# A change to a kernel

A Trainium2 kernel in raw Bass. Each change is traced through the code before it is run; then its result is given, and at the end why.

## The inputs

From the reference program:

~~~python
D_MODEL = 1024
BATCH = 1
SEQ = 1024
DEPTH = 1
DEC_BATCH = 8
DEC_SEQ = 8
PAST_LEN = 1024
PAGE_SIZE = 128
D_MIX = D_MODEL
H_DIFF = 4
QK_HEAD_DIM = D_MIX // 16
V_HEAD_DIM = 2 * QK_HEAD_DIM
DIFF_WIDTH = H_DIFF * V_HEAD_DIM
A_GROUPS = 4
A_WIDTH = D_MIX - DIFF_WIDTH
A_GROUP_DIM = A_WIDTH // A_GROUPS
CHUNK = 128
Q_COLS = H_DIFF * 2 * QK_HEAD_DIM
K_COLS = Q_COLS
V_COLS = DIFF_WIDTH
IN_COLS = Q_COLS + K_COLS + V_COLS + 2 * A_WIDTH
D_FF = 11 * D_MODEL // 4
CONV_W = 3
REL_BUCKETS = 32
REL_MAX_EXACT = REL_BUCKETS // 2
REL_MAX_DIST = 128
Q_BLOCK = 128
NORM_EPS = 1e-6
SUBLN_EPS = 1e-5
NEG_INF = -1e30
kernel_name = "hymba_diffattn_chunkmlp_convffn_step"
_drawn_inputs = setup_inputs
def setup_inputs(seed: int = 0) -> dict:
    key = jax.random.key(seed)
    ks = jax.random.split(key, 32)
    f = jnp.float32
    n_pages = PAST_LEN // PAGE_SIZE
    n_pool = (DEC_BATCH * n_pages * 5) // 4
    def nrm(k, shape, scale=1.0):
        return jax.random.normal(k, shape, f) * scale
    def gain(k, shape):
        return 1.0 + 0.05 * jax.random.normal(k, shape, f)
    page_table = jax.random.permutation(ks[5], n_pool)[:DEC_BATCH * n_pages]
    page_table = page_table.reshape(DEC_BATCH, n_pages).astype(jnp.int32)
    return {
        "x_prompt": nrm(ks[0], (BATCH, SEQ, D_MODEL)),
        "x_sample": nrm(ks[1], (DEC_BATCH, DEC_SEQ, D_MODEL)),
        "cache_k": nrm(ks[2], (DEPTH, n_pool, PAGE_SIZE, H_DIFF, 2 * QK_HEAD_DIM)),
        "cache_v": nrm(ks[3], (DEPTH, n_pool, PAGE_SIZE, H_DIFF, V_HEAD_DIM)),
        "state_conv": nrm(ks[4], (DEPTH, DEC_BATCH, CONV_W - 1, 2 * D_FF)),
        "page_table": page_table,
        "rel_bias": nrm(ks[6], (REL_BUCKETS, H_DIFF), 0.5),
        "norm_mix_pre": gain(ks[7], (DEPTH, D_MODEL)),
        "norm_mix_post": gain(ks[8], (DEPTH, D_MODEL)),
        "norm_ffn_pre": gain(ks[9], (DEPTH, D_MODEL)),
        "norm_ffn_post": gain(ks[10], (DEPTH, D_MODEL)),
        "w_in": nrm(ks[11], (DEPTH, D_MODEL, IN_COLS), D_MODEL ** -0.5),
        "lambda_q1": nrm(ks[12], (DEPTH, QK_HEAD_DIM), 0.1),
        "lambda_k1": nrm(ks[13], (DEPTH, QK_HEAD_DIM), 0.1),
        "lambda_q2": nrm(ks[14], (DEPTH, QK_HEAD_DIM), 0.1),
        "lambda_k2": nrm(ks[15], (DEPTH, QK_HEAD_DIM), 0.1),
        "subln_gain": gain(ks[16], (DEPTH, V_HEAD_DIM)),
        "sgu_ln_gain": gain(ks[17], (DEPTH, A_WIDTH)),
        "sgu_ln_bias": nrm(ks[18], (DEPTH, A_WIDTH), 0.02),
        "w_spatial": nrm(ks[19], (DEPTH, A_GROUPS, CHUNK, CHUNK), CHUNK ** -0.5),
        "b_spatial": 1.0 + nrm(ks[20], (DEPTH, A_GROUPS, CHUNK), 0.02),
        "w_out": nrm(ks[21], (DEPTH, D_MIX, D_MODEL), D_MIX ** -0.5),
        "w_up": nrm(ks[22], (DEPTH, D_MODEL, 2 * D_FF), D_MODEL ** -0.5),
        "conv_w": nrm(ks[23], (DEPTH, CONV_W, 2 * D_FF), CONV_W ** -0.5),
        "conv_b": nrm(ks[24], (DEPTH, 2 * D_FF), 0.02),
        "w_down": nrm(ks[25], (DEPTH, D_FF, D_MODEL), D_FF ** -0.5),
    }
def setup_inputs(seed=0):
    import zlib
    import numpy as np
    out = dict(_drawn_inputs(seed))
    spreads = {}
    factors = {'lambda_q2': 64.0,
     'sgu_ln_bias': 2.993,
     'b_spatial': 15.268,
     'conv_b': 3.468,
     'lambda_q1': 4.275,
     'subln_gain': 5.384}
    for name, (base, spread) in spreads.items():
        noise = np.random.default_rng([zlib.crc32(name.encode()), seed]).standard_normal(out[name].shape)
        drawn = base * np.exp(spread * noise) if base else spread * noise
        out[name] = __import__('jax').numpy.asarray(drawn.astype(out[name].dtype))
    for name, factor in factors.items():
        out[name] = (out[name] * factor).astype(out[name].dtype)
    return out
~~~

## The kernel

This version passes the check below. Parts that the changes do not touch are left out, as marked.

~~~python
import math
from contextlib import ExitStack
import numpy as np
import concourse.bass as bass
from concourse import mybir
ALU = mybir.AluOpType
ACT = mybir.ActivationFunctionType
AX = mybir.AxisListType
F32 = mybir.dt.float32
F32R = mybir.dt.float32r
I32 = mybir.dt.int32
P = 128
D = 1024
KD = D // P
SEQ = 1024
QB = SEQ // P
NB, DS = 8, 8
NS = NB * DS
NTOK = NS + SEQ
CW = 364
NPAD = 3 * CW
STEPS = SEQ // P + 1
H, DH, DV = 4, 64, 128
# ... lines 24 to 26 left out
AW = 512
# ... lines 28 to 46 left out
def bucket_lines():
    dist = 2 * P - 1 - np.arange(LINE)
    table = np.zeros((BUCKETS + 1, LINE), np.float32)
    for x, d in enumerate(dist):
# ... lines 51 to 63 left out
def build(nc, x_prompt, x_sample, cache_k, cache_v, state_conv, page_table, rel_bias,
# ... lines 65 to 72 left out
def _program(ctx, nc, x_prompt, x_sample, cache_k, cache_v, state_conv, page_table, rel_bias,
# ... lines 74 to 79 left out
    def at(name, offset, shape, dt=F32):
        return nc.alloc_sbuf_tensor_at(name, shape, dt, offset=BASE + offset)
    class Region:
        def __init__(self, start, end):
            self.at, self.end = start, end
        def put(self, name, shape, dt=F32):
            t = at(name, self.at, shape, dt)
            self.at += (int(np.prod(shape[1:])) * 4 + 31) // 32 * 32
            assert self.at <= self.end, (name, self.at, self.end)
            return t
    TOP = 212800
    ACT_BYTES = KD * NPAD * 4
    act_hi = at("act_hi", 0, [P, KD, NPAD], F32R)
    act_lo = at("act_lo", ACT_BYTES, [P, KD, NPAD], F32R)
    keep = Region(2 * ACT_BYTES, 2 * ACT_BYTES + 14000)
    ident = keep.put("ident", [P, P])
    far_min = keep.put("far_min", [P, 4, 2])
    pages = keep.put("pages", [1, NB * NPAGE], I32)
    keep.put("spare", [P, P - 8 - NB * NPAGE])
    gain = keep.put("gain", [P, D])
    sub_gain = keep.put("sub_gain", [P, DV])
    small = keep.put("small", [P, 256])
# ... lines 102 to 121 left out
    stat = keep.put("stat", [P, 128])
# ... lines 123 to 128 left out
    smp_nmax = stat[:, 60:64]
    smp_sum = stat[:, 64:68]
    smp_recip = stat[:, 68:72]
    smp_coef = stat[:, 72:76]
    s_ssq = stat[:, 80:88]
    s_mean = stat[:, 88:96]
    s_rstd = stat[:, 96:104]
    ssq2 = small[:, 180:189]
    rstd2 = small[:, 190:199]
    mean_sq2 = small[:, 200:209]
    ssq3 = small[:, 210:219]
    rstd3 = small[:, 220:229]
    mean_sq3 = small[:, 230:239]
    SCRATCH = keep.at
    scratch = keep.put("scratch", [P, 512])
# ... lines 144 to 151 stand in the diff
    proj = Region(R0, TOP)
    qT = proj.put("qT", [P, H, NTOK])
    kT = proj.put("kT", [P, H, NTOK])
    R1 = proj.at
# ... lines 156 to 161 stand in the diff
    w_hi = proj.put("w_hi", [P, 2, KD, GC], F32R)
    w_lo = proj.put("w_lo", [P, 2, KD, GC], F32R)
    norm = Region(R0, R1)
    x_in = norm.put("x_in", [P, 3, D])
    x_nrm = norm.put("x_nrm", [P, 2, D])
    junk = norm.put("junk", [P, D])
    ws_nat = norm.put("ws_nat", [P, AG, P])
    ws_bd = norm.put("ws_bd", [NS, AG, NS])
    gate = Region(proj.at, TOP)
    wsT = gate.put("wsT", [P, AG, P])
    wbT = gate.put("wbT", [NS, AG, NS])
    bs = gate.put("bs", [P, AG, P])
    bs_smp = gate.put("bs_smp", [P, AG, NB, DS])
    ln_g = gate.put("ln_g", [P, AW])
    ln_b = gate.put("ln_b", [P, AW])
    g_sum = gate.put("g_sum", [P, 2, AG, P])
    k_rows = gate.put("k_rows", [P, 2, AW])
    early = Region(R1, R2)
    rel_sb = early.put("rel_sb", [BUCKETS, H])
    rel_rep = early.put("rel_rep", [P, H, P])
    lines_sb = early.put("lines_sb", [P, LINE])
    line_out = early.put("line_out", [P, H, LINE])
    lam_in = early.put("lam_in", [P, 4, DH])
    lam_prod = early.put("lam_prod", [P, 2, DH])
    toeplitz = nc.dram_tensor("toeplitz", [H, P, LINE], F32)
    res = at("res", 0, [P, KD, NPAD])
    lo_place = Region(ACT_BYTES, 2 * ACT_BYTES)
    kt_a, kt_b, kt_mid = (lo_place.put(n, [P, 2, 4, 2, H, 32]) for n in ("kt_a", "kt_b", "kt_mid"))
    prob0 = lo_place.put("prob0", [P, 2, SEQ])
    s_prob0_late = lo_place.put("s_prob0_late", [P, 512])
    s_prob0 = at("s_prob0", 2 * ACT_BYTES + 1024, [P, 512])
    BIAS = TOP - 3 * H * 2 * P * 4
    bias = Region(BIAS, TOP)
    qp = bias.put("qp", [P, NB, H, 32])
    bias_sb = bias.put("bias_sb", [P, H, 4 * P])
    vpage0 = at("vpage0", R1, [P, NPAGE, 512])
    att = Region(R2, BIAS)
    kt_first = att.put("kt_first", [P, 2, 4, 2, H, 32])
    prob1 = att.put("prob1", [P, SEQ])
    AT_SB = att.at
    at_sb = att.put("at_sb", [P, 2, SEQ])
    o_nrm = att.put("o_nrm", [P, QB, DV])
    V1 = att.at
    vpage1 = att.put("vpage1", [P, NPAGE, 512])
    s_at = att.put("s_at", [P, NPAGE, NS])
    c_mat = att.put("c_mat", [P, 3, NS])
    own = att.put("own", [P, NB // 2, NS])
# ... lines 209 to 215 stand in the diff
    HEAD = NTOK * 4
    wo_place = [R0 + 4 * D * k for k in range(3)] + [R0 + H * HEAD + 4 * D * k for k in range(3)] + [R0 + 12 * D, R0 + H * HEAD + 12 * D]
    wo_raw = [at(f"wo_raw{k}", a, [P, D]) for k, a in enumerate(wo_place)]
    wo_lo = [at(f"wo_lo{k}", a, [P, D], F32R) for k, a in enumerate(wo_place)]
    gain_post = at("gain_post", BIAS + 4 * D, [P, D])
    gain2 = at("gain2", BIAS + 8 * D, [P, D])
    assert 12 * D <= 3 * HEAD and 16 * D <= H * HEAD
    prj = Region(R2 - STEPS * AW * 4, V1)
    wo_hi = prj.put("wo_hi", [P, KD, D], F32R)
    x_res = prj.put("x_res", [P, 2, D])
    prj = Region(R1, R2 - STEPS * AW * 4)
    y_nrm = prj.put("y_nrm", [P, 2, D])
    x_mid = prj.put("x_mid", [P, 2, D])
    s_sq = at("s_sq", S_SQ, [P, 512])
    prj = Region(V1, BIAS + 4 * D)
    x2_nrm = prj.put("x2_nrm", [P, 2, D])
    junk2 = prj.put("junk2", [P, D])
    KEEP_STATES = prj.at
# ... lines 234 to 236 left out
    conv_place = Region(prj.at, TOP)
    ffn = Region(R0, KEEP_STATES)
# ... lines 239 to 246 left out
    WU_AT = R2 - STEPS * AW * 4
# ... lines 248 to 252 left out
    h_sb = [ffn.put("h_gate", [P, NPAD]), at("h_up", SCRATCH, [P, NPAD])]
    g_hi = ffn.put("g_hi", [P, 2, NS + NTOK], F32R)
    g_lo = ffn.put("g_lo", [P, 2, SEQ], F32R)
    RAW_END = conv_place.at
    conv = conv_place.put("conv", [P, 2, NTOK])
    cp_nat = at("cp_nat", RAW_END + 4 * NTOK, [2 * JF, 2, P])
    G_HI, G_LO = 4 * (NS + NTOK), 4 * SEQ
    g2_hi = [at("g2_hi0", RAW_END - G_HI - G_LO, [P, NS + NTOK], F32R), at("g2_hi1", 0, [P, NS + NTOK], F32R)]
    g2_lo = [at("g2_lo0", RAW_END - G_LO, [P, SEQ], F32R), at("g2_lo1", G_HI, [P, SEQ], F32R)]
    wd2_hi = [at(f"wd2_hi{e}", WU_AT + 4 * D * e, [P, D], F32R) for e in range(2)]
    wd2_lo = [at(f"wd2_lo{e}", WU_AT + 4 * D * (2 + e), [P, D], F32R) for e in range(2)]
    PS = ctx.enter_context(nc.psum_tensor("PS", [P, 8, 512], F32))
    def sem(name):
        return ctx.enter_context(nc.semaphore(name))
# ... lines 267 to 271 left out
    slot_loaded = [sem(f"slot_loaded{i}") for i in range(3)]
# ... lines 273 to 285 left out
    job_ready = sem("job_ready")
# ... lines 287 to 301 left out
    gate_mul = sem("gate_mul")
    gated_kept = sem("gated_kept")
    sgu_stored = sem("sgu_stored")
# ... lines 305 to 320 left out
    turn_ready = sem("turn_ready")
# ... lines 322 to 335 left out
    GROUPS = [("va", 0), ("va", 1), ("u", 0), ("u", 1), ("k", 0), ("k", 1), ("q", 0), ("q", 1), ("v", 0), ("v", 1)]
    W_COL = {"va": AC, "u": UC, "k": KC, "q": QC, "v": VC}
    CHUNKS = [slice(CW * c, CW * (c + 1)) for c in range(3)]
    KEPT = [slice(CW * c, min(CW * (c + 1), NTOK)) for c in range(3)]
# ... lines 340 to 342 left out
    for g, (kind, half) in enumerate(GROUPS):
# ... lines 344 to 369 left out
    first_of = {}
    for n, job in enumerate(jobs):
        first_of.setdefault(job[1], n)
    last_k_took = max(took[n][1] for n, job in enumerate(jobs) if job[0] == "k")
    last_gate = max(n for n, job in enumerate(jobs) if job[0] == "gate")
    n_u_done = max(took[n][1] for n, job in enumerate(jobs) if job[0] == "u")
    NSTEP = H * QB
    OB = 4
    def width(i):
        return i % QB + 1 if i // QB < H - 1 else QB - i % QB
    def turns(i):
        return (width(i) + 3) // 4
    def turns_before(i):
        return sum(turns(j) for j in range(i))
# ... lines 384 to 395 left out
    JOINED = (QB, 2 * QB)
    PARTED = (4, QB + 4, 2 * QB + 4)
    def bank_user(i, b):
        return last_user(i - 1 if i - 1 in JOINED else i, b)
    def late_exponent(i):
        return i % 4 == 3 and i < 2 * QB + 4
    def wides_before(i):
        return sum(wide_step(j) for j in range(i))
    def score_from(i):
        return P if width(i) == 5 or i - 1 in JOINED else 512 if second_bank(i) else 0
    def score_cols(i, m):
        return PS[:, 2 * m:2 * m + 2, :].rearrange("p a b -> p (a b)")[:, score_from(i):score_from(i) + P * width(i)]
    def out_bank(i):
        return {NSTEP - 2: 1, NSTEP - 1: 2}.get(i, 6)
# ... lines 410 to 416 stand in the diff
    at_taken = sem("at_taken")
    sqk_ready = sem("sqk_ready")
    qp_ready = sem("qp_ready")
    pv_zero = sem("pv_zero")
    oscore_ready = sem("oscore_ready")
    own_biased = sem("own_biased")
    omax_ready = sem("omax_ready")
    oprob_ready = sem("oprob_ready")
    orows_ready = sem("orows_ready")
    oscaled_ready = sem("oscaled_ready")
    oturn_ready = sem("oturn_ready")
    wo_loaded = [sem(f"wo_loaded{i}") for i in range(2)]
    sscore_ready = sem("sscore_ready")
    smax_ready = sem("smax_ready")
# ... lines 431 to 440 left out
    ahead_ready = sem("ahead_ready")
# ... lines 442 to 489 left out
    cs_kept = sem("cs_kept")
    cs_stored = sem("cs_stored")
    fout_ready = sem("fout_ready")
    y_stored = sem("y_stored")
    OUT_BASE = 16 * len(GROUPS)
    UP_BASE = OUT_BASE
    def unit(u):
        return u // 4, u // 2 % 2, u % 2
    def page_index(u, p):
        pr, c, b2 = unit(u)
        return NPAGE * (2 * pr + b2) + 4 * c + p
    SMP_BANK, AT_BANK, PV_BANK, OWN_BANK = 7, 1, 3, 6
    OWN_AT = 2 * DV
    SMP_STEP = [9, 17, 28]
# ... lines 504 to 517 stand in the diff
            ring.append(("out", (i - 7) // OB))
            ring_taken.append((ot_taken, (i - 7) // OB + 1))
        if i >= 1:
            for t in range(turns_before(i - 1), turns_before(i)):
                ring.append(("turn", t))
                ring_taken.append((at_taken, t + 1))
    TILES = [7, 6, 5, 4, 3, 2, 1, 0, 8]
    WO_SPLIT = [3, 5, 4, 2, 1, 6, 7, 0]
    FIRST_K = [5, 4, 3, 2, 1, 6, 7, 0]
    PIECES = [slice(4, 6), slice(0, 4), slice(6, KD)]
    PIECE_OF = [1, 1, 1, 1, 0, 0, 2, 2]
    def ready_split(t, piece=0):
        return piece + 1 if t == 0 else t + 3
    LAST_TURNS = {("turn", turns_before(NSTEP - 2)): 1, ("turn", turns_before(NSTEP - 1)): 0}
    def ring_bank(kind, n):
        return LAST_TURNS.get((kind, n), 4 + ring.index((kind, n)) % 2)
# ... lines 534 to 544 left out
    x_next, next_gained = at("x_next", ACT_BYTES, [P, D]), at("next_gained", ACT_BYTES + 4 * D, [P, D])
# ... lines 546 to 562 left out
    def load_smp_bias(eng):
        eng.wait_ge(line_stored, 16)
        eng.wait_ge(const_ready, 5)
        for b2 in range(2):
            for h in range(H):
                for m in range(2):
                    r = 32 * h + 16 * b2 + 8 * m
                    base = h * P * LINE + P - 1
                    eng.dma_start(smp_bias[r:r + 8, 0:P], bass.AP(toeplitz, base, [[LINE - 1, 8], [1, P]])).then_inc(sbias_loaded, 16)
                    c = P + DS * (6 + b2)
                    eng.dma_start(smp_bias[r:r + 8, c:c + DS],
                                  bass.AP(toeplitz, base + P, [[LINE - 1, 8], [1, DS]])).then_inc(sbias_loaded, 16)
    def state_rows(states, q, n):
        return states[0].rearrange("b r (j c) -> j (b r) c", c=P)[8 * q:8 * q + n]
    def load_w(sp, p):
        kind, half = GROUPS[p // 2]
# ... lines 579 to 581 left out
    def act_split_w(act, g, halves=(0, 1)):
        for p in [2 * g + a for a in halves]:
            act.wait_ge(w_loaded[p % 2], 16 * (p // 2 + 1))
            if g >= 2:
                act.wait_ge(job_ready, first_of[g - 1])
# ... lines 587 to 594 left out
    def _(sp):
        for s in range(STEPS):
            if s >= 3:
                sp.wait_ge(nrm_ready, s - 2)
            sp.dma_start(x_in[0:rows(s), s % 3, :], x_tiles[s]).then_inc(slot_loaded[s % 3], 16)
# ... lines 600 to 604 left out
            if s == 2:
                sp.dma_start(pages[:], page_table.rearrange("b n -> (b n)").rearrange("(a n) -> a n", a=1)).then_inc(setup_loaded, 16)
                for i, lam in enumerate((lambda_q1, lambda_q2, lambda_k1, lambda_k2)):
                    sp.dma_start(lam_in[:, i, :], lam[0:1, :].to_broadcast([P, DH])).then_inc(setup_loaded, 16)
                sp.dma_start(sub_gain[:], subln_gain[0:1, :].to_broadcast([P, DV])).then_inc(setup_loaded, 16)
            if s == 4:
                for p in range(2, 4):
                    sp.wait_ge(w_lo_ready, p - 1)
                    load_w(sp, p)
            if s == 5:
                sp.dma_start(ws_nat[:], w_spatial[0].rearrange("g t s -> t g s")).then_inc(gate_loaded, 16)
                sp.wait_ge(const_ready, 6)
                for b in range(NB):
                    o = slice(DS * b, DS * (b + 1))
                    sp.dma_start(ws_bd[o, :, o], w_spatial[0, :, 0:DS, 0:DS].rearrange("g t s -> t g s")).then_inc(gate_loaded, 16)
                sp.dma_start(bs[:], b_spatial[0:1].to_broadcast([P, AG, P])).then_inc(gate_loaded, 16)
                sp.dma_start(ln_g[:], sgu_ln_gain[0:1, :].to_broadcast([P, AW])).then_inc(gate_loaded, 16)
                sp.dma_start(ln_b[:], sgu_ln_bias[0:1, :].to_broadcast([P, AW])).then_inc(gate_loaded, 16)
# ... lines 623 to 636 stand in the diff
            load_w(sp, p)
            if p % 2 == 1 and p // 2 - 2 < len(PAIR_SETS):
                for n in PAIR_SETS[p // 2 - 2]:
                    load_pair(n)
        load_smp_bias(sp)
        sp.dma_start(select_sb[:], select[:, :]).then_inc(sel_loaded, 16)
        sp.dma_start(gain_col, subln_gain.rearrange("a d -> d a")).then_inc(sel_loaded, 16)
        sp.wait_ge(gate_mul, STEPS)
        for i in range(2):
            sp.wait_ge(krow_stored[i], 16 * ((STEPS + 1 - i) // 2))
# ... lines 647 to 655 stand in the diff
                dst = kt[u][32 * j:32 * j + 32].rearrange("a n i p h t -> a (n i) (p h t)")
                sp.dma_start(dst, src).then_inc(kt_loaded[kt_place(u)], 16)
        def load_values(b):
            if b >= 2:
# ... lines 660 to 665 stand in the diff
        def load_w_out(ks):
# ... lines 667 to 674 stand in the diff
            if half == 1:
# ... lines 676 to 682 stand in the diff
            load_values(2 * pr)
            load_keys(4 * pr + 4)
            load_values(2 * pr + 1)
            load_keys(4 * pr + 5)
        sp.wait_ge(score_ready, 2 * QB * (H - 1))
        load_w_out(range(3))
        load_keys(2 * NB - 2)
        load_w_out(range(3, 6))
        load_keys(2 * NB - 1)
        load_values(NB - 2)
        sp.wait_ge(score_ready, 2 * NSTEP)
        load_w_out(range(6, KD))
        load_values(NB - 1)
        sp.wait_ge(nmax_ready, 2 * NSTEP)
        sp.dma_start(gain_post[:], norm_mix_post[0:1, :].to_broadcast([P, D])).then_inc(gain_loaded, 16)
# ... lines 698 to 728 left out
        def load_ffn(i, first, last):
            for t in range(2 if first else 0, 4):
                sp.wait_ge(wu_lo_ready, 4 * i + t - 1)
                c0 = (t % 2) * FF + P * (t // 2) + 2 * P * i
                src = w_up[0, :, bass.ds(c0, P)].rearrange("(k p) c -> p k c", p=P)
                sp.dma_start(wu_raw[:, t % 2], src).then_inc(w_loaded[t % 2], 16)
            for e in range(2):
                if not first:
                    sp.wait_ge(wd_lo_ready, 2 * i + e - 1)
                sp.dma_start(wd_raw[:, e, :], w_down[0, bass.ds(2 * P * i + P * e, P), :]).then_inc(wd_loaded[e], 16)
# ... lines 739 to 749 left out
        for j, q in enumerate(STATES_FIRST):
# ... lines 751 to 753 left out
        for j, q in enumerate(STATES_LAST):
# ... lines 755 to 764 left out
    def _(act):
        def take_job(n):
            kind, g, half, f, c = jobs[n]
            act.wait_ge(job_ready, n + 1)
            if kind == "va":
                nc.scalar.activation(va[0:rows(c), c, GC * half:GC * half + GC], PS[0:rows(c), bank_of[n], 0:GC],
                                     ACT.Gelu_apprx_tanh).then_inc(act_took, 1)
            elif kind == "u":
                act.wait_ge(line_stored, 16)
                act.wait_ge(lam_step, 3)
                w = KEPT[c].stop - KEPT[c].start
                nc.scalar.activation(uT[:, 2 * half + f, KEPT[c]], PS[:, bank_of[n], 0:w],
                                     ACT.Gelu_apprx_tanh).then_inc(act_took, 1)
            else:
                if c >= 2:
                    act.wait_ge(krow_stored[c % 2], 16 * (c // 2))
                nc.scalar.copy(k_rows[0:rows(c), c % 2, :], PS[0:rows(c), bank_of[n], :]).then_inc(act_took, 1)
                act.wait_ge(act_took, took[n][1])
                act.dma_start(k_out[c], k_rows[0:rows(c), c % 2, :]).then_inc(krow_stored[c % 2], 16)
# ... lines 784 to 790 stand in the diff
                src = PS[:, (2 * s + h) % 4, :].rearrange("p (k t) -> p k t", k=4)[:, :, 0:rows(s)]
                nc.scalar.copy(act_hi[:, 4 * h:4 * h + 4, cols(s)], src).then_inc(xt_hi_ready, 1)
        act.dma_start(rel_sb[:], rel_bias[:, :]).then_inc(line_loaded, 16)
        act.wait_ge(const_ready, 1)
        act.dma_start(lines_sb[0:BUCKETS + 1, :], lines[:, :]).then_inc(line_loaded, 16)
        act.wait_ge(const_ready, 4)
        nc.scalar.activation(stat[:, 104:105], neg_half, ACT.Square)
        for s in range(STEPS):
            act.wait_ge(slot_loaded[s % 3], 16 * (s // 3 + 1))
            if s >= 1:
                act.wait_ge(ssq_ready, s)
            nc.scalar.activation(junk[0:rows(s), :], x_in[0:rows(s), s % 3, :], ACT.Square,
                                 accum_out=ssq[0:rows(s), s:s + 1]).then_inc(ssq_ready, 1)
            if s >= 2:
                xt_hi(s - 1)
# ... lines 806 to 813 left out
                act_split_w(act, 1)
            if s == 4:
                act.wait_ge(line_taken, H)
                act.dma_start(bass.AP(toeplitz, 0, [[LINE, P], [P * LINE, H], [1, LINE]]), line_out[:]).then_inc(line_stored, 16)
        xt_hi(STEPS - 1)
        act.wait_ge(ws_turned, 1)
        nc.scalar.copy(wsT[:], PS[:, 2, :].rearrange("p (g t) -> p g t", g=AG)).then_inc(ws_taken, 1)
        act.wait_ge(ws_turned, 2)
        nc.scalar.copy(wbT[:], PS[0:NS, 3, 0:AG * NS].rearrange("p (g t) -> p g t", g=AG)).then_inc(ws_taken, 1)
        for n in range(STEPS - 3, STEPS):
            take_job(n)
        split = 1
        for n, (kind, g, half, f, c) in enumerate(jobs):
            if g > split - 1 and g + 1 < len(GROUPS) and g + 1 > split:
                split = g + 1
# ... lines 829 to 838 stand in the diff
        nc.scalar.activation(lam_exp, lam_sum, ACT.Exp).then_inc(lam_exp_ready, 1)
        def exponent(i, m):
            act.wait_ge(nmax_ready, 2 * i + m + 1)
            if m == 0 and i >= 2:
                act.wait_ge(turn_ready, turns_before(i - 1))
            if m == 1 and i >= 1:
                act.wait_ge(mix_ready, i)
            w = P * width(i)
            dst = prob0[:, i % 2, 0:w] if m == 0 else prob1[:, 0:w]
            nc.scalar.activation(dst, score_cols(i, m), ACT.Exp, scale=-1.0, bias=nmax[:, i % 4, m:m + 1],
                                 accum_out=prob_sum[:, i % 4, m:m + 1]).then_inc(prob_ready, 1)
        def take_turned(i):
            for t in range(turns(i)):
                at_turn = turns_before(i) + t
                act.wait_ge(turn_ready, at_turn + 1)
# ... lines 854 to 892 left out
        def split_ahead(t, piece=0):
            if t == 0 and piece == 0:
                act.wait_ge(gated_kept, AG)
                act.wait_ge(sscore_ready, 2 * (2 * NB - 2) + 2)
                act.wait_ge(turn_ready, turns_before(NSTEP - 3))
            if t == 0 and piece == 1:
                act.wait_ge(sscore_ready, 4 * NB)
# ... lines 900 to 915 left out
        def split_w_out(k):
# ... lines 917 to 921 left out
            elif k < 6:
                act.wait_ge(sscore_ready, 2)
# ... lines 924 to 927 left out
        act.wait_ge(job_ready, len(jobs))
        exponent(0, 0)
        exponent(0, 1)
        for i in range(NSTEP):
# ... lines 932 to 955 left out
            if i in SMP_STEP:
                smp_take(SMP_STEP.index(i))
# ... lines 958 to 1089 left out
        for j, q in enumerate(STATES_FIRST):
# ... lines 1091 to 1099 left out
        for t, pos in enumerate(NORM_POS[:STEPS - 1]):
# ... lines 1101 to 1111 left out
        for p, (bank, cs) in enumerate(LAST_PIECES):
# ... lines 1113 to 1115 left out
        for j, q in enumerate(STATES_LAST):
# ... lines 1117 to 1121 left out
        for p, (bank, cs) in enumerate(LAST_PIECES):
# ... lines 1123 to 1126 left out
    def _(pool):
# ... lines 1128 to 1137 left out
        def root(src, dst, i, n, scale, eps, done_sem):
            nc.gpsimd.tensor_scalar(mean_sq[0:n, i:i + 1], src, scale, eps, ALU.mult, ALU.add).then_inc(pool_step, 1)
            own_step(pool, pool_step)
            nc.gpsimd.tensor_tensor(dst, mean_sq[0:n, i:i + 1], neg_half[0:n], ALU.pow).then_inc(done_sem, 1)
# ... lines 1142 to 1148 left out
        for i, w in enumerate((wsT, wbT)):
# ... lines 1150 to 1162 left out
        pool.dma_start(sgu_v_sample[0].rearrange("b t c -> (b t) c"), va[0:NS, STEPS - 1, :]).then_inc(sgu_stored, 16)
        pool.wait_ge(sgu_stored, 16)
        pool.wait_ge(gate_mul, STEPS)
# ... lines 1166 to 1169 left out
        pool.wait_ge(job_ready, len(jobs))
# ... lines 1171 to 1180 left out
        pool.wait_ge(sscore_ready, 4 * NB)
        pool.wait_ge(turn_ready, turns_before(NSTEP))
        nc.gpsimd.memset(act_lo[:, :, NTOK:].bitcast(F32), 0.0).then_inc(pad_zero, 1)
        def root2(src, mean, dst, t, src_sem, n, done_sem):
# ... lines 1185 to 1188 left out
            nc.gpsimd.tensor_tensor(dst[0:r, c], mean[0:r, c], neg_half[0:r], ALU.pow).then_inc(done_sem, 1)
# ... lines 1190 to 1201 left out
        def ffn_pool(i, first, last):
# ... lines 1203 to 1206 left out
            nc.gpsimd.tensor_copy(cwi[:], cw[:, :, :, bass.ds(2 * i, 2)]).then_inc(cwi_ready, 1)
            for half in range(2):
                nc.gpsimd.tensor_copy(hsw[:, half, :, :, 0:2], stT[:, bass.ds(JF * half + 2 * i, 2)]).then_inc(hsp_ready, 1)
# ... lines 1210 to 1212 left out
        def keep_states(i):
            for half in range(2):
                nc.gpsimd.tensor_copy(stT[:, bass.ds(JF * half + 2 * i, 2)], hsw[:, half, :, :, DS:]).then_inc(cs_kept, 1)
                nc.gpsimd.tensor_copy(cpT[:, bass.ds(JF * half + 2 * i, 2)], cpw[:, half]).then_inc(cs_kept, 1)
# ... lines 1217 to 1225 left out
        for t, pos in enumerate(NORM_POS[:STEPS - 1]):
# ... lines 1227 to 1243 left out
    def _(dve):
        def bias_tables():
# ... lines 1246 to 1248 left out
            for h in range(H):
# ... lines 1250 to 1287 left out
                dve_split_w(dve, 0, (1,))
            if s == 1:
                take_line(2)
            if s == 2:
                take_line(3)
                lam_tables()
            if s == 8:
                dve_split_w(dve, 1)
        xt_lo(STEPS - 1)
        split = 1
        def layer_stats(s):
            r = rows(s)
            dve.wait_ge(act_took, STEPS + s + 1)
            nc.vector.bn_stats(ln_stats[0:r, 8 * s:8 * s + 6], va[0:r, s, :]).then_inc(dve_step, 1)
            own_step(dve, dve_step)
# ... lines 1303 to 1313 stand in the diff
            dve.wait_ge(ln_rstd_ready, s + 1)
            nc.vector.tensor_scalar(va[0:r, s, :], va[0:r, s, :], ln_mv[0:r, s, 0:1], ln_rstd[0:r, s:s + 1],
                                    ALU.subtract, ALU.mult).then_inc(vc_ready, 1)
        def far_max(i, m):
            dve.wait_ge(first_ready, 2 * wides_before(i) + m + 1)
            nc.vector.tensor_reduce(far_min[:, i % 4, m:m + 1], score_cols(i, m)[:, 0:edge(i)], AX.X, ALU.min).then_inc(far_ready, 1)
        def near_max(i, m):
            h, w = i // QB, P * width(i)
            dve.wait_ge(score_ready, 2 * (i + 1 if i in JOINED else i) + m + 1)
            if wide_step(i):
                dve.wait_ge(far_ready, 2 * wides_before(i) + m + 1)
            c = edge(i) if wide_step(i) else 0
            near = score_cols(i, m)[:, c:w]
            nc.vector.tensor_tensor_reduce(near, near, bias_sb[:, h, 4 * P - (w - c):4 * P], 1.0,
                                           far_min[:, i % 4, m:m + 1] if wide_step(i) else -NEG, ALU.add, ALU.min,
# ... lines 1329 to 1347 left out
        def place_queries():
            dve.wait_ge(qp_zero, 1)
            dve.wait_ge(sqk_ready, 2)
            for b2 in range(2):
                for m in range(2):
                    d = slice(DH * m, DH * m + DH)
                    dst = qp[d].rearrange("p (r b) h c -> p r b h c", b=2)[:, :, b2, :, 16 * b2 + DS * m:16 * b2 + DS * m + DS]
                    src = sq[d].rearrange("p h (r b q) -> p r b h q", b=2, q=DS)[:, :, b2]
                    nc.vector.tensor_copy(dst, src).then_inc(qp_ready, 1)
# ... lines 1357 to 1366 left out
        def smp_softmax(pr, c):
            dve.wait_ge(sscore_ready, 8 * pr + 4 * c + 4)
# ... lines 1369 to 1421 left out
        def split_w_out(k):
            dve.wait_ge(wo_hi_ready, WO_SPLIT.index(k) + 1)
# ... lines 1424 to 1427 left out
            dve.wait_ge(lam_step, 4)
            nc.vector.tensor_tensor(neg_lam, lam_dif, lam_exp[:, 0:1], ALU.subtract).then_inc(lam_ready, 1)
            place_queries()
            dve.wait_ge(sel_loaded, 32)
            dve.wait_ge(lam_ready, 1)
            nc.vector.scalar_tensor_tensor(row_coef, select_sb[:, 65:66], neg_lam, select_sb[:, 64:65],
                                           ALU.mult, ALU.add).then_inc(rowcoef_step, 1)
            nc.vector.tensor_scalar(gain_col, gain_col, 1.0 - LAM_INIT, None, ALU.mult).then_inc(rowcoef_step, 1)
            dve.wait_ge(bias_loaded, 16)
            dve.wait_ge(bias_zero, 1)
            for i in range(2):
                for m in range(2):
                    near_max(i, m)
        for n, (kind, g, half, f, c) in enumerate(jobs):
# ... lines 1442 to 1457 stand in the diff
            if kind in ("q", "k"):
                w = KEPT[c].stop - KEPT[c].start
                dst = (qT if kind == "q" else kT)[:, 2 * half + f, KEPT[c]]
                if kind == "q":
                    nc.vector.tensor_scalar(dst, PS[:, bank_of[n], 0:w], -DH ** -0.5, None, ALU.mult).then_inc(dve_took, 1)
                else:
                    nc.vector.tensor_copy(dst, PS[:, bank_of[n], 0:w]).then_inc(dve_took, 1)
            elif kind == "gate":
                s, w = c, rows(c)
                b_of = bs[:] if s < STEPS - 1 else bs_smp[:].rearrange("p g b t -> p g (b t)")
                if s == 0:
                    dve.wait_ge(act_took, n_u_done)
                    dve.wait_ge(gate_loaded, 16 * (4 + NB))
                    dve.wait_ge(bs_ready, NB)
                if s >= 2:
                    dve.wait_ge(gate_mul, s - 1)
                ps = PS[:, bank_of[n], :].rearrange("p (g t) -> p g t", g=AG)[:, :, 0:w]
                nc.vector.tensor_tensor(g_sum[:, s % 2, :, 0:w], ps, b_of, ALU.add).then_inc(dve_took, 1)
                dve.wait_ge(dve_took, took[n][1])
                nc.vector.tensor_tensor(uT[:, :, cols(s)], g_sum[:, s % 2, :, 0:w], uT[:, :, cols(s)],
                                        ALU.mult).then_inc(gate_mul, 1)
            else:
                r = rows(c)
                vh = slice(GC * half, GC * half + GC)
                if c == 0 and half == 0:
                    dve.wait_ge(job_ready, last_gate + 1)
                    dve.wait_ge(sgu_stored, 16)
                nc.vector.tensor_copy(v_all[0:r, c, vh], PS[0:r, bank_of[n], 0:GC]).then_inc(dve_took, 1)
# ... lines 1486 to 1492 stand in the diff
                if wide_step(i):
                    far_max(i, 0)
                    far_max(i, 1)
                else:
                    near_max(i, 0)
            if i == 3:
                out_norm(i - 3)
            if i >= 1:
                mix(i - 1)
            if i == 1:
                own_max()
            if i in ZERO_STEP and i >= 28:
                zero_values()
            if i == NSTEP - 3:
# ... lines 1507 to 1526 left out
            if i - 1 in SMP_STEP:
                take_rows(SMP_STEP.index(i - 1))
# ... lines 1529 to 1548 left out
        def x2_lo(t):
            for h in range(2):
                dve.wait_ge(xt_hi_ready, 2 * STEPS + 2 * t + h + 1)
                src = PS[:, turn_bank(t, h), :].rearrange("p (k t) -> p k t", k=4)[:, :, 0:rows(t)]
                dst = cols(TILES[t])
                nc.vector.tensor_tensor(act_lo[:, 4 * h:4 * h + 4, dst], src, act_hi[:, 4 * h:4 * h + 4, dst].bitcast(F32),
# ... lines 1555 to 1559 left out
        for t in range(STEPS):
# ... lines 1561 to 1593 left out
            if t == 2:
                for g in range(2):
                    dve.wait_ge(oturn_ready, g + 1)
                    src = PS[:, 1 + g, :].rearrange("p (b h c) -> p h b c", b=4, h=H)[:, :, :, 0:DS]
                    dst = res[:, 0:H, 4 * DS * g:4 * DS * g + 4 * DS].rearrange("p h (b q) -> p h b q", b=4)
                    nc.vector.tensor_scalar(dst, src, gain_col, None, ALU.mult).then_inc(sout_ready, 1)
# ... lines 1600 to 1612 left out
        def add_down(base, n):
            t, half = n // 2, n % 2
            dve.wait_ge(down_ready, base + n + 1)
            dst = y_acc[:, t, 512 * half:512 * half + 512]
            nc.vector.tensor_tensor(dst, dst, PS[:, 6 + half, :], ALU.add).then_inc(ybank_free, 1)
# ... lines 1618 to 1719 left out
        def last_add(t, half):
            s, n = LAST_TILES[t], 2 * t + half
            dve.wait_ge(down_ready, SHARES + n + 1)
            dst = y_acc[:, s, 512 * half:512 * half + 512]
            nc.vector.tensor_tensor(dst, dst, PS[:, LAST_BANK[t % 4] + half, :], ALU.add).then_inc(ybank_free, 1)
        def last_piece(p):
            bank, cs = LAST_PIECES[p]
            dve.wait_ge(down_ready, SHARES + 2 * (STEPS - 1) + p + 1)
            dst = y_acc[:, STEPS - 2, cs]
            nc.vector.tensor_tensor(dst, dst, PS[:, bank, 0:cs.stop - cs.start], ALU.add).then_inc(ybank_free, 1)
# ... lines 1730 to 1744 left out
        def fold_sample():
            dve.wait_ge(half_moved, 16)
            dve.wait_ge(ybank_free, SHARES + 2 + 2)
            dst = y_acc[0:NS, STEPS - 1, :]
            nc.vector.tensor_tensor(dst, dst, y_fold, ALU.add).then_inc(half_added, 1)
# ... lines 1750 to 1790 left out
    def _(pe):
# ... lines 1792 to 1797 left out
        def project(n):
            kind, g, half, f, c = jobs[n]
            if n == first_of[g]:
# ... lines 1801 to 1806 left out
            if kind == "krow":
                if c == 0:
                    pe.wait_ge(dve_took, last_k_took)
                for h in range(H):
# ... lines 1811 to 1819 left out
            else:
# ... lines 1821 to 1828 left out
                for i, (lhs, rhs) in enumerate(pairs):
# ... lines 1830 to 1833 left out
            mm.then_inc(job_ready, 1)
# ... lines 1835 to 1860 left out
        for i, (w, n) in enumerate(((ws_nat, P), (ws_bd, NS))):
# ... lines 1862 to 1866 left out
        def scores(i, only=None):
# ... lines 1868 to 1874 left out
            for j, (c, e) in enumerate(parts):
# ... lines 1876 to 1893 left out
        def ring_free(kind, n):
            at_fill = ring.index((kind, n))
# ... lines 1896 to 1924 left out
                bank = 0
            first = min(width(OB * g), width(OB * g + OB - 1))
            for i in range(OB * g, OB * g + OB):
                c0 = P * (width(i) - first)
                mm = nc.tensor.transpose(PS[:, bank, c0:c0 + P], o_nrm[:, i % QB, :], ident[:])
            mm.then_inc(ot_ready, 1)
        def own_scores():
            pe.wait_ge(qp_ready, 4)
            for pr in range(NB // 2):
                for b2 in range(2):
                    for h in range(H):
                        mm = nc.tensor.matmul(PS[32 * h:32 * h + 32, OWN_BANK, NS * pr:NS * pr + NS], qp[:, 2 * pr + b2, h, :], sk[:, h, :],
                                              start=(b2 == 0), stop=(b2 == 1))
            mm.then_inc(oscore_ready, 1)
        def smp_scores(j):
# ... lines 1940 to 1946 stand in the diff
                out = PS[32 * h:32 * h + 32, SMP_BANK, ks].rearrange("r (p i t) -> r i p t", p=2, t=32)
                mm = nc.tensor.matmul(out, qp[:, 2 * pr + b2, h, :], kt[u][:, j % 2, :, :, h, :],
                                      start=(j % 4 == 0), stop=(j % 4 == 3))
            mm.then_inc(sscore_ready, 1)
        def smp_turn(pr):
            pe.wait_ge(cmat_ready, 3 * pr + 3)
            for p in range(NPAGE):
                mm = nc.tensor.matmul(PS[:, AT_BANK, NS * p:NS * p + NS], s_prob[pr][p // 4][:, P * (p % 4):P * (p % 4) + P], c_mat[:, p // 4, :],
                                      start=True, stop=True)
            mm.then_inc(sat_ready, 1)
            pe.wait_ge(pv_zero, pr + 1)
            nc.tensor.matmul(PS[0:NS, PV_BANK, OWN_AT:OWN_AT + NS], own[:, pr, :], c_mat[:, 2, :], start=True, stop=True).then_inc(sat_ready, 1)
        def smp_weigh(b):
            pr, b2 = b // 2, b % 2
# ... lines 1961 to 1963 left out
            for p in range(NPAGE):
                for h in range(H):
# ... lines 1966 to 1968 left out
            for h in range(H):
# ... lines 1970 to 1973 left out
        for i in range(NSTEP):
# ... lines 1975 to 1982 left out
            if i in SMP_STEP:
                smp_turn(SMP_STEP.index(i))
            if i - 1 in SMP_STEP:
                smp_weigh(2 * SMP_STEP.index(i - 1) + 1)
# ... lines 1987 to 2002 left out
            if i in SMP_STEP:
                smp_weigh(2 * SMP_STEP.index(i))
# ... lines 2005 to 2026 left out
        def out_products(t, k, first, last):
            parts = ((act_hi, wo_hi[:, k]), (act_hi, wo_lo[k]), (act_lo, wo_hi[:, k]))[:3 if t < STEPS - 1 else 2]
            for half in range(2):
                for j, (a, w) in enumerate(parts):
# ... lines 2031 to 2033 left out
        for t in range(STEPS):
# ... lines 2035 to 2038 left out
            for j, k in enumerate(FIRST_K if t == 0 else range(KD)):
# ... lines 2040 to 2042 left out
                if t == 0:
                    pe.wait_ge(wo_lo_ready, WO_SPLIT.index(k) + 1)
# ... lines 2045 to 2081 left out
        def up_chunk(half, c):
            parts = [(a, b, k) for k in range(KD) for a, b in ((wu_hi, act_hi), (wu_hi, act_lo), (wu_lo, act_hi))]
            for j, (a, b, k) in enumerate(parts):
# ... lines 2085 to 2099 left out
        def ffn_pe(i, first, last):
            for t in range(4):
# ... lines 2102 to 2111 left out
                if last and t == 3:
                    pe.wait_ge(cs_kept, 4 * (NIT - 1))
                    pe.wait_ge(ybank_free, SHARES + 2)
                    for j, q in enumerate(STATES_FIRST):
# ... lines 2116 to 2131 left out
        def down_share(i):
# ... lines 2133 to 2135 left out
            for n in range(YJ):
# ... lines 2137 to 2139 left out
                for j, (g, w, e) in enumerate(parts):
# ... lines 2141 to 2149 left out
        def share_before(t, half):
            for j, (g, w, e) in enumerate(down_parts(LAST_TILES[t])):
                nc.tensor.matmul(PS[:, LAST_BANK[t % 4] + half, :], g, w[:, e, 512 * half:512 * half + 512], start=(j == 0), stop=False)
        def share_last(t, half):
            for e in range(2):
# ... lines 2155 to 2163 left out
                for j, (g, w) in enumerate(parts):
# ... lines 2165 to 2191 left out
        for bank, cs in LAST_PIECES:
            pe.wait_ge(ybank_free, SHARES + 2 + PIECE_FREE[bank])
            whole = [(g, w[:, e], e) for g, w, e in down_parts(STEPS - 2)] + [(g, w, e) for e in range(2) for g, w in last_parts(STEPS - 2, e)]
            for j, (g, w, e) in enumerate(whole):
# ... lines 2196 to 2199 left out
        for j, q in enumerate(STATES_LAST):
# ... lines 2201 to 2204 left out
_INS = ["x_prompt", "x_sample", "cache_k", "cache_v", "state_conv", "page_table", "rel_bias",
# ... lines 2206 to 2208 left out
_OUTS = [(1, SEQ, D), (NB, DS, D), (1, 1, SEQ, H, 2 * DH), (1, 1, SEQ, H, DV), (1, 1, 2, 2 * FF),
         (1, NB, DS, H, 2 * DH), (1, NB, DS, H, DV), (1, NB, 2, 2 * FF), (1, NB, DS, AW)]
def kernel(**inputs):
# ... lines 2212 to 2223 left out
    for i, shape in enumerate(_OUTS):
# ... lines 2225 to 2228 left out
~~~

## The check

Each version is built for the chip and then run in the instruction-level simulator with its race detector on. The run must end, and the outputs must be finite and agree with the reference within bounds. A version can fail by a data race, a semaphore race, a deadlock, NaN or inf, wrong values, a read of memory that it has not written, or a refusal by the build. The simulator fills memory that was never written with NaN and refuses most reads of bytes that still belong to an earlier tile.

## Change 1, to the kernel above

~~~diff
--- before.py
+++ after.py
@@ -144,8 +144,7 @@
     v_smp = keep.put("v_smp", [P, AW])
     smp_bias = keep.put("smp_bias", [P, P + 14 * DS])
     select_sb = keep.put("select_sb", [P, 66])
-    k_tok = [at("k_tok0", 2 * ACT_BYTES + 1024, [P, 2, 512]), at("k_tok1", SCRATCH, [P, 2, 512]),
-             at("k_tok2", keep.at, [P, 2, 512])]
+    k_turned = [at("k_turned0", 2 * ACT_BYTES + 1024, [P, 2 * 512]), at("k_turned1", SCRATCH, [P, 2 * 512])]
     keys_t = nc.dram_tensor("keys_t", [4 * NB, 4, 32, 4, 2 * H * 32], F32)
     sq, sk = (at(n, 2 * ACT_BYTES + 1024 + 1024 * i, [P, H, NS]) for i, n in enumerate(("sq", "sk")))
     R0 = keep.at
@@ -156,6 +155,7 @@
     uT = proj.put("uT", [P, AG, NTOK])
     va = proj.put("va", [P, STEPS, AW])
     R2 = proj.at
+    k_tok = [at(f"k_tok{i}", a + 4096 * (i % 3), [P, 2, 512]) for i, a in enumerate(3 * [R0] + 3 * [R2 - STEPS * AW * 4])]
     v_all = at("v_all", R2 - STEPS * AW * 4, [P, STEPS, AW])
     GC = 256
     w_raw = proj.put("w_raw", [P, 2, 4, GC])
@@ -209,7 +209,7 @@
     s_own = att.put("s_own", [NS, NS])
     S_SQ = att.at
     s_prob1 = att.put("s_prob1", [P, 512])
-    kt = [kt_first] + [kt_a, kt_mid, kt_b] * 5
+    kt = [kt_first, at("kt_second", V1, [P, 2, 4, 2, H, 32])] + [kt_a, kt_mid, kt_b] * 5
     vpage = [vpage0, vpage1]
     s_prob = [[s_prob0, s_prob1], [s_prob0, s_prob1], [s_prob0_late, s_prob1], [s_prob0, s_prob1]]
     o_rows = [scratch, at("o_rows1", 2 * ACT_BYTES + 3072, [P, 512])]
@@ -410,7 +410,7 @@
     sbias_loaded = sem("sbias_loaded")
     sel_loaded = sem("sel_loaded")
     ktok_turned = sem("ktok_turned")
-    ktok_stored = sem("ktok_stored")
+    ktok_stored = [sem(f"ktok_stored{i}") for i in range(2)]
     kt_loaded = [sem(f"kt_loaded{i}") for i in range(3)]
     vp_loaded = [sem(f"vp_loaded{i}") for i in range(2)]
     qp_zero = sem("qp_zero")
@@ -504,14 +504,18 @@
     ZERO_STEP = [8, 16, 28, 32]
     NPAIR = NB * NPAGE // 2
     PAIR_SETS = [range(0, 5), range(5, 10), range(10, 15), range(15, 20), range(20, 25), range(25, 29), range(29, 32)]
-    TOK_OF = [2 * (n % 2) if n < 25 else 0 for n in range(NPAIR)]
+    NQ_PAIR = 25
+    TOK_OF = [n % 3 if n < NQ_PAIR else 3 + n % 3 for n in range(NPAIR)]
     def jobs_of(g):
         return [n for n, job in enumerate(jobs) if job[1] == g]
     PAIR_AT = [jobs_of(k + 1)[j * len(jobs_of(k + 1)) // len(pairs)] for k, pairs in enumerate(PAIR_SETS) for j in range(len(pairs))]
-    def tok_uses(n):
-        return TOK_OF[:n].count(TOK_OF[n])
+    NORM_AT = [first_of[2] + 1 + s for s in range(STEPS + 1)]
+    def slot_count(n):
+        return 48 + 32 * (sum(b % 3 == TOK_OF[n] % 3 for b in TOK_OF[:n]) + 1)
     def kt_place(u):
-        return max(u - 1, 0) % 3
+        return (u - 2) % 3 if u >= 2 else u
+    def kt_count(u):
+        return 64 * (sum(kt_place(v) == kt_place(u) for v in range(u)) + 1)
     ring, ring_taken = [], []
     for i in range(NSTEP + 1):
         if i < NSTEP and i % OB == 3 and i >= 7:
@@ -623,14 +627,17 @@
         n_pool = cache_k.shape[1]
         def load_pair(n):
             b = TOK_OF[n]
-            if tok_uses(n):
-                sp.wait_ge(ktok_turned, max(m for m in range(n) if TOK_OF[m] == b) + 1)
-            else:
+            if n == 0:
                 sp.wait_ge(nrm_ready, STEPS)
+            if n == NQ_PAIR:
+                sp.wait_ge(gate_mul, STEPS)
+                sp.wait_ge(sgu_stored, 16)
+            if n >= 3:
+                sp.wait_ge(ktok_turned, n - 2)
             for a in range(2):
                 at_page = page_index(n // 2, 2 * (n % 2) + a)
                 page = sp.value_load(pages[0:1, at_page:at_page + 1], min_val=0, max_val=n_pool - 1)
-                sp.dma_start(k_tok[b][:, a, :], cache_k[0, bass.ds(page, 1)].rearrange("a t h d -> t (a h d)")).then_inc(slot_loaded[b], 16)
+                sp.dma_start(k_tok[b][:, a, :], cache_k[0, bass.ds(page, 1)].rearrange("a t h d -> t (a h d)")).then_inc(slot_loaded[b % 3], 16)
         sp.wait_ge(setup_loaded, 16 * 6)
         for p in range(4, 2 * len(GROUPS)):
             sp.wait_ge(w_lo_ready, p - 1)
@@ -647,9 +654,9 @@
         skewed = bass.AP(toeplitz, P - 1, [[LINE - 1, P], [P * LINE, H], [1, 2 * P]])
         sp.dma_start(bias_sb[:, :, 2 * P:], skewed).then_inc(bias_loaded, 16)
         def load_keys(u):
-            if u == 1:
-                sp.wait_ge(kt_loaded[0], 64)
-            if u >= 4:
+            if u in (2, 3):
+                sp.wait_ge(kt_loaded[u - 2], 64)
+            if u >= 5:
                 sp.wait_ge(sscore_ready, 2 * (u - 3) + 2)
             for j in range(4):
                 src = bass.AP(keys_t, (2 * u * 4 * 32 * 4 + j) * 256, [[4 * 256, 32], [32 * 4 * 256, 8], [1, 256]])
@@ -660,6 +667,8 @@
                 sp.wait_ge(pv_ready, b - 1)
             elif b == 0:
                 sp.wait_ge(gated_kept, AG)
+            else:
+                sp.wait_ge(sscore_ready, 4)
             for p in range(NPAGE):
                 page = sp.value_load(pages[0:1, NPAGE * b + p:NPAGE * b + p + 1], min_val=0, max_val=n_pool - 1)
                 sp.dma_start(vpage[b % 2][:, p, :], cache_v[0, bass.ds(page, 1)].rearrange("a t h d -> t (a h d)")).then_inc(vp_loaded[b % 2], 16)
@@ -667,8 +676,11 @@
             for k in ks:
                 sp.dma_start(wo_raw[k][:], w_out[0, P * k:P * k + P, :]).then_inc(wo_loaded[k // 6], 16)
         sp.wait_ge(w_lo_ready, 2 * len(GROUPS))
-        sp.wait_ge(ktok_stored, 16 * NPAIR)
+        for i in range(2):
+            sp.wait_ge(ktok_stored[i], 16 * NPAIR // 2)
         load_keys(0)
+        sp.wait_ge(job_ready, first_of[len(GROUPS) - 1])
+        load_keys(1)
         v_jobs = [n for n, job in enumerate(jobs) if job[0] == "v"]
         for i, n in enumerate(v_jobs):
             kind, g, half, f, s = jobs[n]
@@ -676,7 +688,6 @@
                 sp.wait_ge(*took[n])
                 sp.dma_start(v_out[s], v_all[0:rows(s), s, :]).then_inc(rows_stored, 16)
         sp.wait_ge(job_ready, len(jobs))
-        load_keys(1)
         for pr in range(NB // 2 - 1):
             load_keys(4 * pr + 2)
             load_keys(4 * pr + 3)
@@ -784,7 +795,7 @@
         def store_pair(n):
             act.wait_ge(ktok_turned, n + 1)
             dst = keys_t[n].rearrange("i d j c -> (i d) (j c)")
-            act.dma_start(dst, k_tok[1][:].rearrange("p a c -> p (a c)")).then_inc(ktok_stored, 16)
+            act.dma_start(dst, k_turned[n % 2][:]).then_inc(ktok_stored[n % 2], 16)
         def xt_hi(s):
             for h in range(2):
                 act.wait_ge(xt_ready, 2 * s + h + 1)
@@ -829,10 +840,11 @@
                 act_split_w(act, split)
             if kind in ON_ACT and n >= STEPS:
                 take_job(n)
-            if n in PAIR_AT:
-                store_pair(PAIR_AT.index(n))
+            if n - 1 in PAIR_AT:
+                store_pair(PAIR_AT.index(n - 1))
         last_q_took = max(took[n][1] for n, job in enumerate(jobs) if job[0] == "q")
         act.wait_ge(dve_took, last_q_took)
+        act.wait_ge(ktok_stored[0], 16 * NPAIR // 2)
         nc.scalar.activation(sq[:], qT[:, :, 0:NS], ACT.Copy, scale=-1.0).then_inc(sqk_ready, 1)
         nc.scalar.copy(sk[:], kT[:, :, 0:NS]).then_inc(sqk_ready, 1)
         act.wait_ge(lam_step, 3)
@@ -1303,11 +1315,11 @@
             nc.vector.bn_aggr(ln_mv[0:r, s, :], ln_stats[0:r, 8 * s:8 * s + 6]).then_inc(mv_ready, 1)
         def turn_pair(n):
             b = TOK_OF[n]
-            dve.wait_ge(slot_loaded[b], 48 + 32 * (tok_uses(n) + 1))
-            if n >= 1:
-                dve.wait_ge(ktok_stored, 16 * n)
+            dve.wait_ge(slot_loaded[b % 3], slot_count(n))
+            if n >= 2:
+                dve.wait_ge(ktok_stored[n % 2], 16 * (n // 2))
             blocks = k_tok[b][:].rearrange("p a (h j c) -> p j (a h) c", h=H, c=32)
-            turned = k_tok[1][:].rearrange("p a c -> p (a c)").rearrange("p (j n t) -> p j n t", j=4, t=32)
+            turned = k_turned[n % 2][:].rearrange("p (j n t) -> p j n t", j=4, t=32)
             nc.vector.transpose(turned, blocks).then_inc(ktok_turned, 1)
         def center(s):
             r = rows(s)
@@ -1442,16 +1454,16 @@
             if g > split - 1 and g + 1 < len(GROUPS) and g + 1 > split:
                 split = g + 1
                 dve_split_w(dve, split)
-                if g == 2:
-                    for s in range(STEPS):
-                        layer_stats(s)
-                        if s >= 1:
-                            center(s - 1)
-                    center(STEPS - 1)
             if n == len(jobs) - 1:
                 ahead()
             if n in PAIR_AT:
                 turn_pair(PAIR_AT.index(n))
+            if n in NORM_AT:
+                s = NORM_AT.index(n)
+                if s < STEPS:
+                    layer_stats(s)
+                if s >= 1:
+                    center(s - 1)
             if kind in ON_ACT:
                 continue
             dve.wait_ge(job_ready, n + 1)
@@ -1486,7 +1498,7 @@
                 if c == STEPS - 1:
                     dve.wait_ge(dve_took, took[n][1])
                     if half == 0:
-                        dve.wait_ge(ktok_stored, 16 * NPAIR)
+                        dve.wait_ge(ktok_stored[1], 16 * NPAIR // 2)
                     nc.vector.tensor_copy(v_smp[0:NS, vh], v_all[0:NS, c, vh]).then_inc(v_kept, 1)
         for i in range(NSTEP):
             if i >= 2 and early(i):
@@ -1940,7 +1952,7 @@
             u = j // 2
             pr, c, b2 = unit(u)
             ks = slice(2 * P * (j % 2), 2 * P * (j % 2) + 2 * P)
-            pe.wait_ge(kt_loaded[kt_place(u)], 64 * ((u - 1) // 3 + 1 + (kt_place(u) == 0)))
+            pe.wait_ge(kt_loaded[kt_place(u)], kt_count(u))
             if b2 == 0 and u >= 2:
                 pe.wait_ge(sprob_ready, u // 2)
             for h in range(H):
~~~

### Trace

1. The hunks, in order.
 - `k_tok` becomes six buffers, defined after `va`: three at R0 and three at `R2 - STEPS*AW*4`. `k_turned0/1` take the old places of k_tok0 and k_tok1.
 - `kt` gains `kt_second` at V1, and the kt_a/kt_mid/kt_b rotation starts at u=2.
 - `ktok_stored` becomes two semaphores.
 - `TOK_OF`, `NORM_AT`, `slot_count`, `kt_place` and `kt_count` replace the older index helpers.
 - `load_pair` gets new waits. `load_keys` and `load_values` get new guards, and `load_keys(1)` moves earlier.
 - `store_pair` moves one job later and reads `k_turned`. ACT gains a wait before `sq`.
 - `turn_pair` uses the new buffers. The layer-norm block is spread over `NORM_AT`. The `v_smp` wait changes, and PE uses `kt_count`.

2. Places in bytes.
 - k_tok0..2 cover R0..R0+12288. `x_in` [P,3,1024] is exactly those bytes, and `qT` (4*1088*4 = 17408) starts there.
 - k_tok3..5 cover the first 12288 of va's 18432 bytes, which are steps 0..5.
 - k_turned0 is at 2*ACT_BYTES+1024. The keep items before it are 512+32+256+224 = 1024 bytes, so it is exactly `gain`.
 - k_turned1 is scratch (2048) plus v_smp (2048).
 - No region grows.

3. Can pair 0..2 loads land on a live `x_in`? Pair 0 does `sp.wait_ge(nrm_ready, STEPS)`, and pairs 1 and 2 follow on the same sequencer. All nine tiles are normalized by then. The gain bytes are covered too: the first transpose into k_turned0 waits for slot_loaded, which follows that same wait. Closed.

4. Slot counts.
 - The x tiles give 3*16 = 48 per semaphore.
 - Pair n uses semaphore n%3 in both ranges, because (3+n%3)%3 = n%3.
 - n=0 waits 80, n=3 waits 112, n=25 (slot 1, eight earlier uses) waits 48+32*9 = 336, and n=31 waits 48+32*11 = 400.
 - Pair n loads after `ktok_turned >= n-2`, so pair n-3, the earlier user of that semaphore, has been consumed. Loads for two different uses are never in flight on one semaphore.
 The Trainium skill's DMA page asks for one semaphore per in-flight slot, and that holds here.

5. Stores. Turn n waits `ktok_stored[n%2] >= 16*(n//2)`. For n=2 and n=3 the value is 16, for n=25 it is 192, and for n=31 it is 240, which is every earlier store of that parity. Store n+2 cannot be issued before turn n+2, so one store per semaphore is in flight. The final total is 16*16 = 256, equal to `16 * NPAIR // 2`. SP waits for both before `load_keys(0)`. ACT waits for the even one before writing sq/sk over k_turned0. DVE waits for the odd one before writing v_smp over k_turned1. All three readers are closed.

6. Does moving the store to `n - 1 in PAIR_AT` deadlock against turn n?
 - In a u group (6 jobs, 5 pairs) the positions are 0,1,2,3,4. The turn at job 2 needs the store issued by ACT after job 1. Job 1 is a Gelu taken by ACT, which needs nothing from DVE's job 2.
 - At a group's first job ACT needs the weights of the next group. SP loads those after a pair set that needs turns only up to its third-last member, all in the preceding group's jobs.
 - Pair 31 sits at two thirds of q1, so a following job exists to store it.
 Closed.

7. Reuse of qT bytes. Pair 24 is the last in k_tok0..2, and it is turned during group 5. qT is written by DVE for q jobs in groups 6 and 7, later in DVE's own stream than turn 24's wait for the load, so the load had completed. Pairs 25..31 are turned in groups 6 and 7, and `v_all` is written by DVE in groups 8 and 9. The same holds for their loads.

8. va reuse. Pair 25 waits `gate_mul >= STEPS` and `sgu_stored >= 16`. Gate matmuls are the PE readers of va, and the ninth gate_mul follows all of them. No live byte is overwritten.
 Could the wait hang? Turn 25 is at the first job of group 6, and DVE itself increments gate_mul. If any gate job stood in group 6 or later, DVE would wait for a load that waits for DVE. A gate needs both u halves (`n_u_done`), so it comes after group 3. Its exact placement is in lines 344 to 369, left out. The printed lines show no gate after group 5, and nothing printed forces one there.

9. Spread layer norm. The positions are first_of[2]+1 to first_of[2]+10. Groups 2 and 3 hold 2*2*3 = 12 u jobs, so the last center (s=8) comes at offset 10, before the u jobs end. The call order is unchanged: stats(0), stats(1), center(0), ..., center(8). `layer_stats` waits act_took 10..18, the va1 jobs of group 1. The block sits before `if kind in ON_ACT: continue`, so it is not skipped on u jobs. Closed.

10. `kt_second`. V1 = R2+8192+4096+8192+4096 = R2+24576. In proj, w_raw is 8192 and w_hi 16384, so w_lo starts at R2+24576 too. The 8192 bytes are slot 0 of w_lo, which the even groups appear to use: `act_split_w` for group g waits on `first_of[g - 1]`, that is, the end of group g-2. `load_keys(1)` waits `job_ready >= first_of[9]`, so group 8, the last even group, has been read. Group 9 uses the other slot. Loading before all jobs end is therefore safe.

11. Key rotation. Places are u0→0, u1→1, u2→0, u3→1, u4→2, u5→0. Counts are 64, 64, 128, 128, 64, 192. `load_keys(2)` and `load_keys(3)` first wait for 64 on their semaphore, so uses do not mix. Is u=5 into kt_a early? It waits sscore 2*2+2 = 6, so units 0..2 have been scored, and unit 2 is kt_a's reader. Unit 15 waits 26, covering unit 12, and (12-2)%3 = (15-2)%3 = 1. kt_a, kt_mid and kt_b lie in act_lo and are filled only after `job_ready, len(jobs)`. The list has 17 entries for 16 units.

12. vpage1 overlaps kt_second. `load_values(1)` now waits sscore 4, which covers units 0 and 1. Those scores need only kt 0, kt 1 and the queries, and the earlier code's `load_keys(4)` waited for the same 4 just ahead of `load_values(1)`, so no new cycle appears.

13. Legality. The transpose reads and writes fp32 SBUF with the same rearrangement as before. The store reads 1024 contiguous floats of the just-turned buffer. Each new name is written by its DMA or transpose before it is read.

14. Weighing. The riskiest new accesses are the pair loads over va, closed by `gate_mul` and `sgu_stored`, and kt_second over w_lo, closed by `job_ready, first_of[9]`. What is left is the gate placement of step 8, which could only produce a hang. The forecast is that the version passes.

Verdict before the run: it passes the check (chance of passing: 78 in 100).

### Result

The version failed with a data race.

~~~text
RaceCondition: Single-core race (core 0)
WRITE(act_lo_50) without proper synchronization with prior op WRITE(kt_mid_103) that updates kt_loaded1 to 336, but this WRITE only waited on kt_loaded1 >= 320. The prior op is SDMA packets on HWDGE queue of SP (qSPDynamicHW) engines 0,1,2,3,4,5,6,7,8,9,10,11,12,13,14,15 (#270 on engine 0).
Prior Instruction I-2004 :  SP DMACopy wait:S[sscore_ready]>=26 out=[dt.float32@kt_mid_103_set:[[2048, 32], [256, 8], [1, 256]]] in=[dt.float32@keys_t_set+3932160:[[1024, 32], [32768, 8], [1, 256]]] queue=qSPDynamicHW mode=Copy oob_is_err=True cce_op=AluOpType.bypass single_packet=False ant_dge_precooked=True  update:S[kt_loaded1]+=16
Current Instruction I-3195 : ACT TensorCopy wait:S[turn_ready]>=45 out=[dt.float32r@act_lo_50_set+5328:[[8736, 128], [1092, 2], [1, 128]]] in=[dt.float32@res_100_set+5328:[[8736, 128], [1092, 2], [1, 128]]]  update:S[ahead_ready]++1
~~~

## Trying a fix

The prior write is unit 15's key load: `load_keys` waits `sscore_ready` 2*12+2 = 26, and `kt_loaded1` at 336 is its first DMA after five uses of 64 (320). The current write is `act_lo` k 4 and 5, piece 0 of tile 7. Its byte 5328*4 = 21312 lies in `kt_mid`, bytes 16384 to 24576. `split_ahead` piece 0 waits `sscore_ready` 30, units 0..14 only; piece 1 waits 32. Before the change, units 13, 14, 15 used `kt_a`, `kt_mid`, `kt_b`. `kt_second` shifted the list by one, putting unit 15 in `kt_mid`. A repair must keep unit 15 out of piece 0's bytes. Reordering the rotation restores every old place from unit 2 on, also for `x_next` and `next_gained` over `kt_a`; a stronger wait would cover only this writer.

~~~diff
--- before.py
+++ after.py
@@ -210,5 +210,5 @@
     S_SQ = att.at
     s_prob1 = att.put("s_prob1", [P, 512])
-    kt = [kt_first, at("kt_second", V1, [P, 2, 4, 2, H, 32])] + [kt_a, kt_mid, kt_b] * 5
+    kt = [kt_first, at("kt_second", V1, [P, 2, 4, 2, H, 32])] + [kt_mid, kt_b, kt_a] * 5
     vpage = [vpage0, vpage1]
     s_prob = [[s_prob0, s_prob1], [s_prob0, s_prob1], [s_prob0_late, s_prob1], [s_prob0, s_prob1]]
~~~

Units 13, 14 and 15 return to `kt_a`, `kt_mid` and `kt_b`. Piece 0's wait for 30 then covers the last reader of `kt_mid`, and piece 1's wait for 32 covers `kt_b`. The period stays three, so `kt_place`, `kt_count` and the reuse waits still match, and no space is added. The remaining risk is a second fault hidden by this race, likely around `kt_second` or in left-out lines; the unchanged late placement makes that less probable. Chance of passing: 88 in 100.

The patched version passed the check.

The run confirms that the reordered rotation removes the race, and no second fault showed; the patched version was not run on a chip. The patch cures the fault and keeps `kt_second`, with no wait added. "a stronger wait would cover only this writer" is too narrow: ACT's later instructions would be held too. "A repair must keep unit 15 out of piece 0's bytes" is too strict: raising piece 0's wait to `4 * NB` would order the reported pair as well. That it would be enough alone is not shown, because unit 14 would stay in `kt_a`, and the waits ahead of the writes to `x_next` and `next_gained` there are in lines left out.

## Why change 1 failed

A wait on `sscore_ready` protects a buffer's next writer only if its count includes the buffer's last reader. PE waits for a unit's keys before it scores them, so that count also orders the key load. Before the change, piece 0's wait ended with the last unit in its bytes. A chip is exposed as well: by the Trainium skill's DMA page only the completion semaphore orders such a load, so late keys may overwrite `act_lo`, or the split may overwrite keys that PE has yet to score.

The trace in hindsight. Step 11 went wrong. It computed that unit 15 has (15-2)%3 = 1, without naming the buffer, then closed with "kt_a, kt_mid and kt_b lie in act_lo and are filled only after `job_ready, len(jobs)`". That checks the occupant before the key buffers. The next writer of those bytes, `split_ahead`, was visited by no step. Step 14 is wrong in turn where it says that only the gate placement of step 8 is left, and that only a hang could follow.

The two printed `sscore_ready` waits, `2 * (2 * NB - 2) + 2` for piece 0 and `4 * NB` for piece 1, with `PIECES = [slice(4, 6), slice(0, 4), slice(6, KD)]`, show that piece 0 relies on the last unit being elsewhere. The byte sum would have settled it.

Step 6 has a slip: `load_pair` waits `ktok_turned` n-2, so the last load of a set needs turns up to the one three pairs before it, the fourth-last member in a set of four or more, not the third-last. Its conclusion stands. The possible hang left open in step 8 concerns lines that the patched version keeps, and that version ran to the end.

To carry over. When a rotation of buffers is shifted, work out for each buffer which use is now its last, and compare that use with the wait of whatever next overwrites the buffer's bytes.
